# A change to a kernel

A Trainium2 kernel in Tile for eight cores. Each change is traced through the code before it is run; then its result is given, and at the end why.

## The inputs

From the reference program:

~~~python
D_MODEL = 1024
BATCH = 1
SEQ = 512
DEPTH = 1
HEAD_DIM = 64
N_FOX_HEADS = 8
N_DIL_HEADS = 8
FOX_WIDTH = N_FOX_HEADS * HEAD_DIM
DIL_WIDTH = N_DIL_HEADS * HEAD_DIM
MIX_WIDTH = FOX_WIDTH + DIL_WIDTH
IN_WIDTH = 3 * FOX_WIDTH + N_FOX_HEADS + 3 * DIL_WIDTH
DILATION_PATTERNS = ((128, 1), (512, 4), (2048, 16))
Q_BLOCK = 128
RMS_EPS = 1e-6
NEG_INF = -1e30
PEER_HEADS = 8
PEER_NKEYS = 128
PEER_EXPERTS = PEER_NKEYS * PEER_NKEYS
PEER_TOPK = 16
PEER_QDIM = 256
PEER_HALF = PEER_QDIM // 2
PEER_CHUNK = 128
kernel_name = "hybrid_fox_dilated_peer_block"
_drawn_inputs = setup_float32
def setup_float32(seed: int = 0) -> dict:
    key = jax.random.key(0)
    ks = jax.random.split(key, 14)
    f32 = jnp.float32
    sd = D_MODEL ** -0.5
    x = jax.random.normal(ks[0], (BATCH, SEQ, D_MODEL), f32)
    norm1_g = 1.0 + 0.05 * jax.random.normal(ks[1], (DEPTH, D_MODEL), f32)
    w_in = jnp.concatenate([
        sd * jax.random.normal(ks[2], (DEPTH, D_MODEL, 3 * FOX_WIDTH), f32),
        0.1 * sd * jax.random.normal(ks[3], (DEPTH, D_MODEL, N_FOX_HEADS), f32),
        sd * jax.random.normal(ks[4], (DEPTH, D_MODEL, 3 * DIL_WIDTH), f32),
    ], axis=-1)
    b_forget = 3.0 + 0.1 * jax.random.normal(ks[5], (DEPTH, N_FOX_HEADS), f32)
    w_out = MIX_WIDTH ** -0.5 * jax.random.normal(ks[6], (DEPTH, MIX_WIDTH, D_MODEL), f32)
    norm2_g = 1.0 + 0.05 * jax.random.normal(ks[7], (DEPTH, D_MODEL), f32)
    peer_wq = sd * jax.random.normal(ks[8], (DEPTH, D_MODEL, PEER_HEADS * PEER_QDIM), f32)
    peer_subkeys = PEER_HALF ** -0.5 * jax.random.normal(ks[9], (DEPTH, PEER_HEADS, 2, PEER_NKEYS, PEER_HALF), f32)
    peer_u = sd * jax.random.normal(ks[10], (DEPTH, PEER_EXPERTS, D_MODEL), f32)
    peer_v = (PEER_HEADS ** -0.5) * jax.random.normal(ks[11], (DEPTH, PEER_EXPERTS, D_MODEL), f32)
    normf_g = 1.0 + 0.05 * jax.random.normal(ks[12], (D_MODEL,), f32)
    return {"x": x, "norm1_g": norm1_g, "w_in": w_in, "b_forget": b_forget, "w_out": w_out,
            "norm2_g": norm2_g, "peer_wq": peer_wq, "peer_subkeys": peer_subkeys,
            "peer_u": peer_u, "peer_v": peer_v, "normf_g": normf_g}
def setup_float32(seed=0):
    import zlib
    import numpy as np
    out = dict(_drawn_inputs(seed))
    spreads = {}
    factors = {'b_forget': 23.76}
    for name, (base, spread) in spreads.items():
        noise = np.random.default_rng([zlib.crc32(name.encode()), seed]).standard_normal(out[name].shape)
        drawn = base * np.exp(spread * noise) if base else spread * noise
        out[name] = __import__('jax').numpy.asarray(drawn.astype(out[name].dtype))
    for name, factor in factors.items():
        out[name] = (out[name] * factor).astype(out[name].dtype)
    return out
def setup_inputs():
    return {k: jnp.asarray(v).astype(jnp.bfloat16) for k, v in setup_float32(0).items()}
~~~

## The kernel

This version passes the check below. Parts that the changes do not touch are left out, as marked.

~~~python
import contextlib
import numpy as np
import ml_dtypes
from concourse import bass, mybir
F32 = mybir.dt.float32
BF = mybir.dt.bfloat16
U32 = mybir.dt.uint32
ALU = mybir.AluOpType
ACTF = mybir.ActivationFunctionType
AX = mybir.AxisListType
GROUPS = [list(range(8))]
ALL = ("core_a", "core_b", "hbm")
EPS = 1e-6
BIG = 1e30
def input_shard_spec():
    return {
        "b_forget": (None, ALL),
        "peer_wq": (None, None, ALL),
        "peer_subkeys": (None, ALL, None, None, None),
        "peer_u": (None, ALL, None),
        "peer_v": (None, ALL, None),
    }
def _dil_tables():
    dist = 384 + np.arange(128)[:, None] - np.arange(512)[None, :]
    mult = ((dist <= 128).astype(np.int32) + (dist % 4 == 0) + (dist % 16 == 0)) * (dist >= 0)
    out = np.empty((8, 128, 512), np.float32)
    for h in range(8):
        bias = np.log(np.maximum(mult, 1)) - 2.0 ** (-(h + 1)) * dist
        out[h] = -np.where(mult > 0, bias, -BIG)
    return out.reshape(8 * 128, 512)
def kernel(tc, ins, outs):
# ... lines 32 to 36 left out
    iot8 = np.tile(np.repeat(np.arange(128), 8), (128, 1))
# ... lines 38 to 41 left out
    cf = np.tile(np.arange(128), (128, 2)).astype(np.uint32).view(np.float32)
# ... lines 43 to 52 left out
    with tc.sbuf_pool(name="const", bufs=1) as cp, tc.sbuf_pool(name="big", bufs=1) as bp, \
            tc.sbuf_pool(name="work", bufs=2) as wp, tc.sbuf_pool(name="ov", bufs=1) as ov, \
            tc.psum_pool(name="pst", bufs=2) as pst, tc.psum_pool(name="psa", bufs=3) as psa, tc.psum_pool(name="psu", bufs=1) as psu, \
            tc.psum_pool(name="psb", bufs=2) as psb:
        nc.scalar.preload_act_table_set("natural_log_exp_and_others")
        xs = [ov.tile([128, 2, 1024], BF, name=f"x_sb{h}", offset=32768 + 4096 * h) for h in range(2)]
        cbf_sb = cp.tile([128, 512], BF, name="cbf_sb")
        def load_x(t):
            nc.sync.dma_start(out=xs[t // 2][:, t % 2, :], in_=x[128 * t:128 * (t + 1), :])
# ... lines 62 to 66 left out
        grows = cp.tile([8, 128], BF, name="grows")
        nc.gpsimd.dma_start(out=grows[0:8, :], in_=ins["norm1_g"][0].rearrange("(o p) -> o p", p=128))
        g2row = cp.tile([1, 1024], BF, name="g2row")
        nc.gpsimd.dma_start(out=g2row[:], in_=ins["norm2_g"][0:1, :])
        g2p = cp.tile([1, 1024], BF, name="g2p")
# ... lines 72 to 74 left out
        bfor_b = cp.tile([128, 1], BF, name="bfor_b")
        nc.gpsimd.dma_start(out=bfor_b[:], in_=ins["b_forget"][0:1, :].broadcast_to([128, 1]))
        bfor = cp.tile([128, 1], F32, name="bfor")
        nc.gpsimd.tensor_copy(bfor[:], bfor_b[:])
        sel32 = cp.tile([128, 128], F32, name="sel32")
        w_sb = ov.tile([128, 8, 385], BF, name="w_sb", offset=57344)
        def load_w(i, c0, n):
            nc.sync.dma_start(out=w_sb[:, :, i:i + n],
                              in_=w_in[:, bass.ds(sp * n + c0, n)].rearrange("(o p) c -> p o c", p=128))
# ... lines 84 to 88 left out
        dil_sb = cp.tile([128, 512], F32, name="dil_sb")
# ... lines 90 to 92 left out
        wo_sb = ov.tile([128, 8, 1024], BF, name="wo_sb", offset=98304)
# ... lines 94 to 98 left out
        xos = [bp.tile([32, 1024], BF, name=f"xo_sb{h}") for h in range(2)]
# ... lines 100 to 102 left out
        u_sb = [ov.tile([128, 16, 256], BF, name=f"u_sb{b}", offset=8192 * b) for b in range(4)]
        wq_sb = bp.tile([128, 8, 256], BF, name="wq_sb")
        sk_sb = bp.tile([128, 2, 128], BF, name="sk_sb")
        cf_sb = cp.tile([128, 256], F32, name="cf_sb")
        iotau_sb = cf_sb[:].bitcast(U32).rearrange("p (a b) -> p a b", a=2)
        gfb = cp.tile([16, 1024], BF, name="gfb")
        iota_sb = cp.tile([128, 128, 8], BF, name="iota_sb")
        def load_u(lo, hi, hold=None):
            for b in range(lo, hi):
                if hold is not None:
                    nc.gpsimd.tensor_copy(u_sb[b // 2][0:1, 8 * (b % 2), 0:1], hold)
                for g in range(4):
                    nc.sync.dma_start(out=u_sb[b // 2][32 * g:32 * g + 32, 8 * (b % 2):8 * (b % 2) + 8, :],
                                      in_=u_loc[256 * b:256 * (b + 1), 256 * g:256 * g + 256].rearrange(
                                          "(e j) w -> j e w", j=32))
        epsc = cp.tile([128, 1], F32, name="epsc")
        nc.vector.memset(epsc[:], EPS)
        warm = cp.tile([128, 512], BF, name="warm")
        nc.vector.memset(warm[:], 0.0)
        def warm_up(n, after=None):
            wps = psa.tile([128, 512], F32, name="wps", tag="psa")
            for _ in range(n):
                with (tc.issue_after(after.ins) if after is not None else contextlib.nullcontext()):
                    last = nc.tensor.matmul(wps[:], lhsT=warm[:, 0:128], rhs=warm[:], start=True, stop=True)
            return last
        warm_up(9)
        def pin(after):
            return tc.issue_after(after.ins) if after is not None else contextlib.nullcontext()
        def rms_rstd(dst, ssq, n):
            nc.scalar.activation(dst, ssq, ACTF.Ln, bias=epsc[0:n, :], scale=1.0 / 1024)
            nc.scalar.activation(dst, dst, ACTF.Exp, scale=-0.5)
        def norm1(h):
            xn = ov.tile([128, 2, 1024], BF, name=f"xn{h}", offset=40960 + 4096 * h)
            tps = [(psb if h and d else psa).tile([128, 4, 2, 128], BF, name="tp", tag="psb" if h and d else "psa")
                   for d in range(2)]
            for tl in range(2):
                xt = xs[h][:, tl, :]
                junk = ov.tile([128, 1024], BF, name="junk", offset=65536 + 2048 * (2 * h + tl))
                ss = cp.tile([128, 2], F32, name=f"ss{h}{tl}")
                rstd = cp.tile([128, 1], F32, name=f"rstd{h}{tl}")
                nc.scalar.activation(junk[:, 0:512], xt[:, 0:512], ACTF.Square, accum_out=ss[:, 0:1])
                nc.vector.tensor_tensor_reduce(out=junk[:, 512:1024], in0=xt[:, 512:1024], in1=xt[:, 512:1024],
                                               scale=1.0, scalar=0.0, op0=ALU.mult, op1=ALU.add,
                                               accum_out=ss[:, 1:2])
                nc.vector.tensor_tensor(out=ss[:, 0:1], in0=ss[:, 0:1], in1=ss[:, 1:2], op=ALU.add)
# ... lines 148 to 151 left out
            return tps
        def evac_g(dst, ps, d, act):
            if act:
                return nc.scalar.activation(dst, ps, ACTF.Copy, scale=gT[:, d:d + 1])
            else:
                return nc.vector.tensor_scalar(out=dst, in0=ps, scalar1=gT[:, d:d + 1], scalar2=None, op0=ALU.mult)
        xnTs = [ov.tile([128, 8, 256], BF, name=f"xnT{h}", offset=49152 + 4096 * h) for h in range(2)]
        def evac1(h, tps):
            for d in range(8):
                evac_g(xnTs[h][:, d, :], tps[d // 4][:, d % 4].rearrange("p t c -> p (t c)"), d, d // 4)
        qTs = [bp.tile([128, 256], BF, name=f"qT{h}") for h in range(2)]
        kTs = [bp.tile([128, 256], BF, name=f"kT{h}") for h in range(2)]
        def proj_qk(h, i, dst, after=None):
            pool, tag = (pst, "pst") if (h, i) == (0, 0) else (psb, "psb")
            ps = pool.tile([128, 256], F32, name="ps_qk", tag=tag)
            with pin(after):
                for d in range(8):
                    nc.tensor.matmul(ps[:], lhsT=w_sb[:, d, 128 * i:128 * i + 128], rhs=xnTs[h][:, d, :],
                                     start=(d == 0), stop=(d == 7))
            if h == 1:
                nc.scalar.activation(dst[:], ps[:], ACTF.Copy, scale=-0.125 if i == 0 else 1.0)
            elif i == 0:
                nc.vector.tensor_scalar(out=dst[:], in0=ps[:], scalar1=-0.125, scalar2=None, op0=ALU.mult)
            else:
                nc.vector.tensor_copy(dst[:], ps[:])
        cb = cp.tile([128, 512], F32, name="cb")
        def forget(h, after=None):
            z_ps = (psa if h else psu).tile([128, 256], F32, name="z_ps", tag="psa" if h else "psu")
# ... lines 180 to 182 left out
            az = wp.tile([128, 256], F32, name="az", bufs=1)
            zm = wp.tile([128, 256], F32, name="zm", bufs=1)
            nc.scalar.activation(az[:], z_ps[:], ACTF.Abs, bias=bfor[:])
            with pin(after):
                nc.vector.tensor_scalar(out=zm[:], in0=z_ps[:], scalar1=bfor[:], scalar2=0.0, op0=ALU.add, op1=ALU.min)
            nc.scalar.activation(az[:], az[:], ACTF.Exp, scale=-1.0)
            lnz = nc.scalar.activation(az[:], az[:], ACTF.Ln, bias=1.0)
            with pin(after):
                nc.vector.tensor_tensor_scan(out=cb[:, 256 * h:256 * h + 256], data0=zm[:], data1=az[:],
                                           initial=cb[:, 255:256] if h else 0.0, op0=ALU.add,
                                           op1=ALU.subtract)
            return lastz, lnz
        vaug = bp.tile([128, 4, 2, 65], BF, name="vaug")
        nc.gpsimd.memset(vaug[:, :, :, 64:65], 1.0)
        def proj_v(ts, pool, tag, copy, after=None):
            n = len(ts)
            v_ps = pool.tile([128, n, 128], F32, name="v_ps", tag=tag)
            with pin(after):
                for k, t in enumerate(ts):
                    for d in range(8):
                        last = nc.tensor.matmul(v_ps[:, k, :], lhsT=xnTs[t // 2][:, d, 128 * (t % 2):128 * (t % 2) + 128],
                                                rhs=w_sb[:, d, 256:384], start=(d == 0), stop=(d == 7))
            copy(vaug[:, ts[0]:ts[0] + n, :, 0:64], v_ps[:].rearrange("p t (a b) -> p t a b", a=2))
            return last
        def scores(qb, hd, after=None):
            W = 128 * (qb + 1)
            pr = slice(64 * hd, 64 * hd + 64)
            s_ps = psa.tile([128, 512], F32, name="s_ps", tag="psa")
            lq = qTs[qb // 2][pr, 128 * (qb % 2):128 * (qb % 2) + 128]
            with pin(after):
                if qb > 1:
                    nc.tensor.matmul(s_ps[:, 0:256], lhsT=lq, rhs=kTs[0][pr, :], start=True, stop=True)
                k0 = 256 * (qb // 2)
                last = nc.tensor.matmul(s_ps[:, k0:W], lhsT=lq, rhs=kTs[qb // 2][pr, 0:W - k0], start=True,
                                        stop=(hd == 1))
                if hd == 0:
                    last = nc.tensor.matmul(s_ps[:, W - 128:W], lhsT=ident, rhs=mask_sb, start=False, stop=True)
            return s_ps, last
        os_ = [bp.tile([128, 2, 128], BF, name=f"o_sb{h}") for h in range(2)]
        lastexp = [None]
        lastred = [None]
        def att_p(qb, hd, s_ps, after=None, afterv=None):
            W = 128 * (qb + 1)
            s_sb = wp.tile([128, 512], F32, name="s_sb", bufs=3)
            nm = wp.tile([128, 1], F32, name="nm", bufs=4)
            bias = cb[:, 0:W] if hd == 0 else dil_sb[:, 512 - W:512]
            with pin(afterv):
                lastred[0] = nc.vector.tensor_tensor_reduce(out=s_sb[:, 0:W], in0=s_ps[:, 0:W], in1=bias, scale=1.0, scalar=3e38,
                                               op0=ALU.add, op1=ALU.min, accum_out=nm[:])
            p_sb = wp.tile([128, 512], BF, name="p_sb", bufs=4)
            with pin(after):
                lastexp[0] = nc.scalar.activation(p_sb[:, 0:W], s_sb[:, 0:W], ACTF.Exp, bias=nm[:], scale=-1.0)
            return p_sb
        def att_t(qb, p_sb, after=None, afterc=None):
            W = 128 * (qb + 1)
            pt_ps = pst.tile([128, 512], BF, name="pt_ps", tag="pst")
            with pin(after):
                for kb in range(qb + 1):
                    last = nc.tensor.transpose(pt_ps[:, 128 * kb:128 * kb + 128], p_sb[:, 128 * kb:128 * kb + 128],
                                               ident)
            pT = wp.tile([128, 512], BF, name="pT", bufs=3)
            with pin(afterc):
                nc.vector.tensor_copy(pT[:, 0:W], pt_ps[:, 0:W])
            return pT, last
        def att_o(qb, hd, pT, o_ps, after=None):
            with pin(after):
                for kb in range(qb + 1):
                    last = nc.tensor.matmul(o_ps[:, qb % 2, hd, :], lhsT=pT[:, 128 * kb:128 * kb + 128],
                                            rhs=vaug[:, kb, hd, :], start=(kb == 0), stop=(kb == qb))
            return last
        def att_z(h, o_ps, after=None):
            rz = wp.tile([128, 2, 2, 1], F32, name="rz", bufs=2)
            with pin(after):
                nc.vector.reciprocal(rz[:], o_ps[:, :, :, 64:65])
            return nc.vector.tensor_tensor(out=os_[h][:].rearrange("p t (a b) -> p t a b", a=2), in0=o_ps[:, :, :, 0:64],
                                    in1=rz[:].broadcast_to([128, 2, 2, 64]), op=ALU.mult)
        mxs = [ov.tile([16, 8, 2, 128], BF, name=f"mx{h}", offset=40960 + 4096 * h) for h in range(2)]
        xgs = [ov.tile([128, 2, 1024], BF, name=f"xg{h}", offset=49152 + 4096 * h) for h in range(2)]
        hs = [bp.tile([128, 256], F32, name=f"h_sb{h}") for h in range(2)]
        xn2s = [bp.tile([32, 1024], BF, name=f"xn2{h}") for h in range(2)]
        def e1(h):
            mx = mxs[h]
            with tc.collective(replica_groups=GROUPS, shared_outs=[mx[:]], sems=1, stream=f"e1{h}") as cc:
                inc = cc.remote_dma_broadcast_einops(mx[:], os_[h][:], remote_sem=cc.sems[0],
                                                     rearrange="R (S p) t h -> S p R t h")
                cc.wait_inc(cc.sems[0], inc, acquire=[mx[:]])
        lastmt = [None]
        def mix_t(h, after=None):
            mt_ps = pst.tile([128, 8, 2, 16], BF, name="mt_ps", tag="pst")
            with pin(after):
                for r in range(8):
                    for t in range(2):
                        last = nc.tensor.transpose(mt_ps[:, r, t, :], mxs[h][:, r, t, :], ident[0:16, 0:16])
            mT = bp.tile([128, 8, 32], BF, name=f"mT{h}")
            lastmt[0] = (nc.scalar.copy if h else nc.vector.tensor_copy)(mT[:], mt_ps[:].rearrange("p r t q -> p r (t q)"))
            return mT, last
        def out_proj(h, mT, after=None):
            hp = [psb.tile([128, 256], F32, name="h_ps", tag="psb") for n in range(2)]
            with pin(after):
                for c in range(4):
                    nc.tensor.matmul(hp[c // 2][32 * c:32 * c + 32, :], lhsT=ident[0:32, 0:32],
                                     rhs=xos[h][:, 256 * c:256 * c + 256], start=True, stop=False)
                for r in range(8):
                    for c in range(4):
                        lastp = nc.tensor.matmul(hp[c // 2][32 * c:32 * c + 32, :], lhsT=mT[:, r, :],
                                                 rhs=wo_sb[:, r, 256 * c:256 * c + 256], start=False, stop=(r == 7))
            return hp, lastp
        def norm2(h, hp, lastp, later=None, afterv=None):
            junk2 = wp.tile([128, 256], BF, name="junk2", bufs=1)
            sq = cp.tile([128, 1], F32, name=f"sq{h}")
            for n in range(2):
                pr = slice(64 * n, 64 * n + 64)
                nc.scalar.activation(junk2[pr, :], hp[n][pr, :], ACTF.Square, accum_out=sq[pr, :])
            sq_ps = pst.tile([128, 1], F32, name="sq_ps", tag="pst")
            if later:
                lastp = later(lastp)
            with tc.issue_after(lastp.ins):
                lastp = nc.tensor.matmul(sq_ps[:], lhsT=sel32[:], rhs=sq[:], start=True, stop=True)
            rstd2 = cp.tile([128, 1], F32, name=f"rstd2{h}")
            rms_rstd(rstd2[:], sq_ps[:], 128)
            for c in range(4):
                pr = slice(32 * c, 32 * c + 32)
                dst = xn2s[h][:].rearrange("p (c b g j) -> p g c b j", c=4, b=2, g=4)[:, c]
                src = hp[c // 2][pr, :].rearrange("p (c j b) -> p c b j", c=4, b=2)
                if c > 1:
                    aft1 = nc.scalar.activation(dst, src, ACTF.Copy, scale=rstd2[pr, :])
                else:
                    with pin(afterv):
                        aft0 = nc.vector.tensor_scalar(out=dst, in0=src, scalar1=rstd2[pr, :],
                                                       scalar2=None, op0=ALU.mult)
            return lastp, aft0, aft1
        lasth = [None]
        def keep_h(h, hp, aft):
            with tc.issue_after(aft.ins):
                nc.scalar.copy(hs[h][0:64, :], hp[0][0:64, :])
                lasth[0] = nc.scalar.copy(hs[h][64:128, :], hp[1][64:128, :])
        def e2(h):
            xg = xgs[h]
            with tc.collective(replica_groups=GROUPS, shared_outs=[xg[:]], sems=1, stream=f"e2{h}") as cc:
                inc = cc.remote_dma_broadcast_einops(xg[:], xn2s[h][:], remote_sem=cc.sems[0],
                                                     repeat="R (t p) d -> S (R p) t d", sizes={"t": 2})
                cc.wait_inc(cc.sems[0], inc, acquire=[xg[:]])
        xTs = [bp.tile([128, 8, 256], BF, name=f"xT{h}") for h in range(2)]
        lastev = [None, None]
        def tok_t(h, after=None):
            with pin(after):
                for dd in range(4):
                    pool, tag = (psb, "psb") if (dd > 1) != (h == 1) else (psa, "psa")
                    tp = pool.tile([128, 2, 2, 128], BF, name="tp", tag=tag)
                    for e in range(2):
                        d = 2 * dd + e
                        for t in range(2):
                            last = nc.tensor.transpose(tp[:, e, t, :], xgs[h][:, t, 128 * d:128 * d + 128], ident)
                    for e in range(2):
                        d = 2 * dd + e
                        lastev[dd % 2] = evac_g(xTs[h][:, d, :], tp[:, e].rearrange("p t c -> p (t c)"), d + 8, dd % 2)
            return last
        uT = ov.tile([128, 16, 4, 128, 2], BF, name="uT", offset=65536)
        def u_block(i, after=None):
            with pin(after):
                src = u_sb[i // 4][:, 4 * (i % 4):4 * (i % 4) + 4, :].rearrange("p e w -> p (e w)").bitcast(U32)
                dst = uT[:, i].rearrange("p c e b -> p (c e b)").bitcast(U32)
                last = nc.vector.transpose(out=dst.rearrange("p (c e k) -> p e c k", c=4, e=4),
                                    in_=src.rearrange("p (e c k) -> p e c k", e=4, c=4))
            return last
        tps = norm1(0)
        tps1 = norm1(1)
        gps = pst.tile([128, 8], BF, name="gps", tag="pst")
        nc.tensor.transpose(gps[:], grows[:], ident[0:8, 0:8])
        gT = cp.tile([128, 16], F32, name="gT")
        nc.vector.tensor_copy(gT[:, 0:8], gps[:])
        evac1(0, tps)
        evac1(1, tps1)
# ... lines 356 to 358 left out
        lastz, lnz = forget(0)
        sa = [scores(*ua[k], lastz)[0] for k in range(2)]
        proj_v([0, 1], psb, "psb", nc.scalar.copy)
        o_a = psu.tile([128, 2, 2, 65], F32, name="o_ps", tag="psu")
        pts = []
        for hd in (1, 0):
            pt_ps = pst.tile([128, 3, 128], BF, name="pt_ps", tag="pst")
            pts.append(pt_ps)
            for k in range(2):
                s_ps = sa[k] if hd else scores(1 - k, 0)[0]
                p_sb = att_p(1 - k, hd, s_ps, lnz)
                for kb in range(2 - k):
                    lastpt = nc.tensor.transpose(pt_ps[:, 2 * k + kb, :], p_sb[:, 128 * kb:128 * kb + 128], ident)
        for hd in (1, 0):
            pT = wp.tile([128, 512], BF, name="pT", bufs=3)
# ... lines 374 to 379 left out
        proj_qk(1, 0, qTs[1])
        sA, last = scores(3, 1)
        sB, last = scores(2, 1, last)
        e1(0)
        load_u(0, 1, os_[0][0:1, 0, 0:1])
        nc.gpsimd.tensor_copy(wq_sb[0:1, 0, 0:1], os_[0][0:1, 0, 0:1])
        for g in range(4):
            nc.sync.dma_start(out=wq_sb[32 * g:32 * g + 32].rearrange("j (c b) k -> j c (b k)", b=2),
                              in_=wq_loc[256 * g:256 * g + 256, :].rearrange("(c j b) k -> j c (b k)", c=4, b=2))
        load_u(1, 2, os_[0][0:1, 0, 0:1])
        o_b = psu.tile([128, 2, 2, 65], F32, name="o_ps", tag="psu")
        pA = att_p(3, 1, sA)
        mT, last = mix_t(0, last)
        pB = att_p(2, 1, sB, None, lastmt[0])
        last = proj_v([2], psa, "psa", nc.scalar.copy, last)
        hp, last = out_proj(0, mT, last)
        last = proj_v([3], psa, "psa", nc.scalar.copy, last)
        sC, last = scores(3, 0, last)
        ha = norm2(0, hp, last)
        gps2 = pst.tile([128, 8], F32, name="gps2", tag="pst")
        last = ha[0]
        for d in range(8):
            with pin(last):
                last = nc.tensor.matmul(gps2[:, d:d + 1], lhsT=g2p[:, 128 * d:128 * d + 128], rhs=ident[0:1, 0:1],
                                        start=True, stop=True)
        nc.scalar.copy(gT[:, 8:16], gps2[:])
        sD, last = scores(2, 0, last)
        pC = att_p(3, 0, sC, ha[2])
        pD = att_p(2, 0, sD)
        keep_h(0, hp, lastexp[0])
        tA, last = att_t(3, pA, last)
        tB, last = att_t(2, pB, last)
        last = warm_up(2, last)
        tC, last = att_t(3, pC, last)
        last = att_o(3, 1, tA, o_b, last)
        last = att_o(2, 1, tB, o_b, last)
        tD, last = att_t(2, pD, last)
        last = att_o(3, 0, tC, o_b, last)
        last = lasta = att_o(2, 0, tD, o_b, last)
        e2(0)
        nc.gpsimd.tensor_copy(sk_sb[0:1, 0, 0:1], xn2s[0][0:1, 1023:1024])
        nc.sync.dma_start(out=sk_sb[:], in_=sk_loc.rearrange("h k d -> k h d"))
        nc.gpsimd.tensor_copy(cf_sb[0:1, 0:1], xn2s[0][0:1, 1023:1024])
        nc.sync.dma_start(out=cf_sb[:], in_=c_f[:, :])
        load_u(2, 3, xn2s[0][0:1, 1023:1024])
        v_sb = [ov.tile([128, 4, 1024], BF, name=f"v_sb{b}", offset=8192 * b) for b in range(4)]
        def load_v(b):
            nc.gpsimd.tensor_copy(v_sb[b][0:1, 0, 0:1], xTs[1][0:1, 0, 0:1] if b < 2 else rts[1][0:1, 1, 47:48])
            nc.sync.dma_start(out=v_sb[b][:], in_=v_loc[512 * b:512 * (b + 1), :].rearrange("(i p) d -> p i d", p=128))
        rects = [(0, 1, 16), (1, 1, 8), (2, 2, 5), (4, 4, 3), (8, 8, 1)]
        NC_ = sum(n * b for _, n, b in rects)
        rrs = []
        rts = []
        def route_q(half, q2, p, after=None, ds=range(8), ps=None):
            pool, tag = (pst, "pst") if p else (psu, "psu") if half else (psa, "psa")
            if ps is None:
                ps = pool.tile([128, 256], F32, name="ps_q2", tag=tag)
            with pin(after):
                for d in ds:
                    last = nc.tensor.matmul(ps[:], lhsT=wq_sb[:, d, 128 * p:128 * p + 128], rhs=xTs[half][:, d, :],
                                            start=(d == 0), stop=(d == 7))
            if 7 not in ds:
                return last, ps
            nc.scalar.copy(q2[:, p, :], ps[:])
            return last
        def route_s(half, q2, after):
            s_ps = pst.tile([128, 2, 2, 128], F32, name="sc_ps", tag="pst")
            with pin(after):
                for t in range(2):
                    for p in range(2):
                        last = nc.tensor.matmul(s_ps[:, t, p, :], lhsT=q2[:, p, 128 * t:128 * t + 128],
                                                rhs=skT[:, p, :], start=True, stop=True)
            return s_ps, last
        def route(half, s_ps, after=None, aftere=None, afterx=None, fill=None):
            vals = bp.tile([128, 2, 2, 16], F32, name="vals", bufs=2)
            for t in range(2):
                pk = wp.tile([128, 2, 128], F32, name="pk")
                with pin(after):
                    nc.vector.scalar_tensor_tensor(out=pk[:].bitcast(U32), in0=s_ps[:, t].bitcast(U32),
                                                   scalar=0xFFFFFF80, in1=iotau_sb, op0=ALU.bitwise_and,
                                                   op1=ALU.bitwise_or)
                for p in range(2):
                    with pin(afterx if t and p else None):
                        nc.vector.max(out=vals[:, t, p, 0:8], in_=pk[:, p, :])
                    pk2 = wp.tile([128, 128], F32, name="pk2")
                    nc.vector.match_replace(out=pk2[:], in_to_replace=vals[:, t, p, 0:8], in_values=pk[:, p, :],
                                            imm_value=-3e38)
                    lastm = nc.vector.max(out=vals[:, t, p, 8:16], in_=pk2[:])
            idx = bp.tile([128, 2, 2, 16], U32, name="idx", bufs=2)
            if fill:
                with pin(lastm):
                    after = u_block(fill[0])
                after = u_block(fill[0] + 1, after)
            with pin(after):
              nc.vector.tensor_scalar(out=idx[:], in0=vals[:].bitcast(U32), scalar1=127, scalar2=None,
                                    op0=ALU.bitwise_and)
            nc.vector.tensor_scalar(out=idx[:, :, 0, :], in0=idx[:, :, 0, :], scalar1=7, scalar2=None,
                                    op0=ALU.logical_shift_left)
            dv = bp.tile([128, 2, 2, 16], F32, name="dv", bufs=2)
            nc.vector.tensor_tensor(out=dv[:], in0=vals[:], in1=vals[:, :, :, 0:1].broadcast_to([128, 2, 2, 16]),
                                    op=ALU.subtract)
            nc.vector.tensor_scalar(out=dv[:, :, 0, :], in0=dv[:, :, 0, :], scalar1=-0.015625, scalar2=None,
                                    op0=ALU.add)
            cd = bp.tile([128, 2, NC_], F32, name="cd", bufs=2)
            ci = bp.tile([128, 2, NC_], U32, name="ci", bufs=2)
            o = 0
            for a0, n, b in rects:
                src_a = dv[:, :, 0, a0:a0 + n].unsqueeze(3).broadcast_to([128, 2, n, b])
                src_b = dv[:, :, 1, 0:b].unsqueeze(2).broadcast_to([128, 2, n, b])
                ia = idx[:, :, 0, a0:a0 + n].unsqueeze(3).broadcast_to([128, 2, n, b])
                ib = idx[:, :, 1, 0:b].unsqueeze(2).broadcast_to([128, 2, n, b])
                dsti = slice(o, o + n * b)
                nc.vector.tensor_tensor(out=cd[:, :, dsti].rearrange("p t (a b) -> p t a b", a=n), in0=src_a,
                                        in1=src_b, op=ALU.add)
                nc.vector.tensor_tensor(out=ci[:, :, dsti].rearrange("p t (a b) -> p t a b", a=n), in0=ia,
                                        in1=ib, op=ALU.bitwise_or)
                o += n * b
            lastc = nc.vector.scalar_tensor_tensor(out=cd[:].bitcast(U32), in0=cd[:].bitcast(U32), scalar=0xFFFFC000,
                                           in1=ci[:], op0=ALU.bitwise_and, op1=ALU.bitwise_or)
            top = bp.tile([128, 2, 16], F32, name="top", bufs=2)
            after = None
            if fill:
                after = u_block(fill[1] + 1, u_block(fill[1], lastc))
            for t in range(2):
                with pin(after):
                    nc.vector.max(out=top[:, t, 0:8], in_=cd[:, t, :])
                cd2 = wp.tile([128, NC_], F32, name="cd2")
                nc.vector.match_replace(out=cd2[:], in_to_replace=top[:, t, 0:8], in_values=cd[:, t, :],
                                        imm_value=-3e38)
                lastt = nc.vector.max(out=top[:, t, 8:16], in_=cd2[:])
            ge = bp.tile([128, 2, 16], F32, name="ge", bufs=2)
            gz = bp.tile([128, 2], F32, name="gz", bufs=2)
            with pin(aftere):
                lastg = nc.scalar.activation(ge[:], top[:], ACTF.Exp)
            ids = bp.tile([128, 2, 2, 16], U32, name="ids", bufs=2)
            nc.vector.tensor_scalar(out=ids[:, 0], in0=top[:].bitcast(U32), scalar1=7, scalar2=127,
                                    op0=ALU.logical_shift_right, op1=ALU.bitwise_and)
            nc.vector.tensor_scalar(out=ids[:, 1], in0=top[:].bitcast(U32), scalar1=127, scalar2=None,
                                    op0=ALU.bitwise_and)
            rt = bp.tile([128, 2, 48], BF, name="rt", bufs=2)
            nc.vector.tensor_copy(rt[:, :, 0:32].rearrange("p t (j k) -> p j t k", j=2), ids[:])
            rts.append(rt)
            if half == 0:
                route_z(0, ge, gz, rt)
            else:
                later.append(lambda: route_z(1, ge, gz, rt))
            return lastg, lastt
        later = []
        def route_z(half, ge, gz, rt):
            nc.vector.tensor_reduce(out=gz[:], in_=ge[:], axis=AX.X, op=ALU.add)
            nc.vector.reciprocal(gz[:], gz[:])
            nc.vector.tensor_tensor(out=rt[:, :, 32:48], in0=ge[:], in1=gz[:].unsqueeze(2).broadcast_to([128, 2, 16]),
                                    op=ALU.mult)
            rr = bp.tile([16, 8, 2, 48], BF, name="rr", bufs=2)
            with tc.collective(replica_groups=GROUPS, shared_outs=[rr[:]], sems=1, stream=f"e3{half}") as cc:
                inc = cc.remote_dma_broadcast_einops(rr[:], rt[:], remote_sem=cc.sems[0],
                                                     rearrange="R (S q) t f -> S q R t f")
                cc.wait_inc(cc.sems[0], inc, acquire=[rr[:]])
            rrs.append(rr)
        aTs = [ov.tile([128, 16, 256], BF, name=f"aT{h}", offset=32768 + 8192 * h) for h in range(2)]
        def hid_mm(h, i, after=None):
            pool, tag = (psb, "psb") if (h, i) == (0, 6) else (psa, "psa")
            ps = pool.tile([128, 2, 256], F32, name="hid_ps", tag=tag)
            with pin(after):
                for e in range(2):
                    for d in range(8):
                        last = nc.tensor.matmul(ps[:, e, :], lhsT=uT[:, i + e, d // 2, :, d % 2], rhs=xTs[h][:, d, :],
                                                start=(d == 0), stop=(d == 7))
            return ps, last
        def hid_g(h, i, ps, after=None):
            with pin(after):
                return nc.scalar.activation(aTs[h][:, i:i + 2, :], ps[:], ACTF.Gelu)
        def hid(h, i, after=None, afterg=None):
            ps, last = hid_mm(h, i, after)
            return last, hid_g(h, i, ps, afterg)
        grs = []
        ros = []
        def gates_ro(half, after):
            rr = rrs[half]
            ro_ps = pst.tile([128, 3, 2, 16], BF, name="ro_ps", tag="pst")
            rc = bp.tile([16, 2, 3, 8, 16], BF, name="rc", bufs=2)
# ... lines 561 to 567 left out
            ro = bp.tile([128, 3, 32], BF, name="ro", bufs=2)
            nc.scalar.copy(ro[:], ro_ps[:].rearrange("p j t q -> p j (t q)"))
            ros.append(ro)
            return last
        gTs = []
        def gates_oh(half, q, after=None):
            ro = ros[half]
            oh = wp.tile([128, 2, 128, 8], BF, name="oh", bufs=3)
            def bc(j):
                return ro[:, j, 8 * q:8 * q + 8].unsqueeze(1).broadcast_to([128, 128, 8])
            with pin(after):
                nc.vector.tensor_tensor(out=oh[:, 0], in0=iota_sb[:], in1=bc(0), op=ALU.is_equal)
                nc.vector.tensor_tensor(out=oh[:, 1], in0=iota_sb[:], in1=bc(1), op=ALU.is_equal)
            return oh, nc.vector.tensor_tensor(out=oh[:, 1], in0=oh[:, 1], in1=bc(2), op=ALU.mult)
        def gates_mm(half, q, oh, after=None):
            if q == 0:
                gTs.append(ov.tile([128, 8, 16, 32], BF, name=f"gT_sb{half}", offset=49152 + 8192 * half))
            for g in range(2):
                g_ps = psb.tile([128, 4, 128], F32, name="g_ps", tag="psb")
# ... lines 587 to 591 left out
                t0 = 8 * q + 4 * g
                nc.scalar.copy(gTs[half][:, :, :, t0:t0 + 4].rearrange("p s i t -> p t (s i)"), g_ps[:])
            return after
        def e4(half):
            if half == 0:
                grs.extend(ov.tile([128, 8, 16, 32], BF, name=f"gr{h}", offset=98304 + 8192 * h) for h in range(2))
            gr = grs[half]
            with tc.collective(replica_groups=GROUPS, shared_outs=[gr[:]], sems=1, stream=f"e4{half}") as cc:
                inc = cc.remote_dma_broadcast_einops(gr[:], gTs[half][:], remote_sem=cc.sems[0],
                                                     rearrange="R p S i t -> S p R i t")
                cc.wait_inc(cc.sems[0], inc, acquire=[gr[:]])
            return gr
        def weigh(half, gr, after):
            with pin(after):
                for i in range(16):
                    a = aTs[half][:, i, :].rearrange("p (t s q) -> p t s q", t=2, s=8)
                    last = nc.vector.tensor_tensor(out=a, in0=a, in1=gr[:, :, i, :].rearrange("p s (t q) -> p t s q", t=2),
                                                   op=ALU.mult)
            return last
        zb = att_z(1, o_b)
        e1(1)
        load_u(3, 6, os_[1][0:1, 0, 0:1])
        last = tok_t(0, lasta)
        ul = lastev[0]
        for i in range(2):
            ul = u_block(i, ul)
        skT = bp.tile([128, 2, 128], BF, name="skT")
        skp = pst.tile([128, 2, 128], BF, name="skp", tag="pst")
        for p in range(2):
            with pin(last):
                last = nc.tensor.transpose(skp[:, p, :], sk_sb[:, p, :], ident)
        with pin(ul):
            ul = nc.vector.tensor_copy(skT[:], skp[:])
        for i in range(2, 6):
            ul = u_block(i, ul)
        q2a = bp.tile([128, 2, 256], BF, name="q2", bufs=2)
        last = route_q(0, q2a, 0, last)
        mT, last = mix_t(1, last)
        last, q2p = route_q(0, q2a, 1, last, range(4))
        hp, last = out_proj(1, mT, last)
        h0 = []
        def fill0(after):
            after = route_q(0, q2a, 1, after, range(4, 8), q2p)
            return after
        hb = norm2(1, hp, last, fill0, ul)
        keep_h(1, hp, hb[2])
        e2(1)
        nc.gpsimd.tensor_copy(iota_sb[0:1, 0, 0:1], xn2s[1][0:1, 1023:1024])
        nc.sync.dma_start(out=iota_sb[:], in_=c_iota[:, :].rearrange("p (c t) -> p c t", t=8))
        nc.sync.dma_start(out=gfb[:], in_=ins["normf_g"][:].unsqueeze(0).broadcast_to([16, 1024]))
        load_u(6, 8, xn2s[1][0:1, 1023:1024])
        h0, last = hid_mm(0, 0, hb[0])
        sc, last = route_s(0, q2a, last)
        h1, last = hid_mm(0, 2, last)
        last = tok_t(1, last)
        gl = hid_g(0, 0, h0, lasth[0])
        gl = hid_g(0, 2, h1, gl)
        q2b = bp.tile([128, 2, 256], BF, name="q2", bufs=2)
        last = route_q(1, q2b, 0, last)
        last = route_q(1, q2b, 1, last)
        last, gl = hid(0, 4, last, gl)
        gea, rtt = route(0, sc, ul, gl, lastev[0], (6, 8))
        sc, last = route_s(1, q2b, last)
        ul = rtt
        for i in range(10, 16):
            ul = u_block(i, ul)
        for k in range(3, 8):
            last, gl = hid(0, 2 * k, last, gea)
            if k == 7:
                last = gates_ro(0, last)
        last, gl = hid(1, 0, last, gl)
        gea, rtt = route(1, sc, ul, gl)
        oh0, vl = gates_oh(0, 0, rtt)
        oh1, vl = gates_oh(0, 1, vl)
        later[0]()
        for b in range(4):
            load_v(b)
        last = hid(1, 2, last, gea)[0]
        last = gates_mm(0, 0, oh0, last)
        oh0, vl = gates_oh(0, 2, vl)
        last = hid(1, 4, last, gea)[0]
        last = gates_mm(0, 1, oh1, last)
        oh1, vl = gates_oh(0, 3, vl)
        last = hid(1, 6, last, gea)[0]
        last = gates_mm(0, 2, oh0, last)
        last = gates_ro(1, last)
        oh0, vl = gates_oh(1, 0, vl)
        last = hid(1, 8, last, gea)[0]
        last = gates_mm(0, 3, oh1, last)
        gr0 = e4(0)
        oh1, vl = gates_oh(1, 1, vl)
        last = hid(1, 10, last, gea)[0]
        last = gates_mm(1, 0, oh0, last)
        last = hid(1, 12, last, gea)[0]
        last = gates_mm(1, 1, oh1, last)
        last, lastg = hid(1, 14, last, gea)
        oh0, vl = gates_oh(1, 2, vl)
        last = gates_mm(1, 2, oh0, last)
        vl = weigh(0, gr0, vl)
        h16s = []
        def load_h16(h):
            h16s.append(ov.tile([16, 2, 1024], F32, name=f"h16{h}", offset=49152 + 8192 * h))
            for t in range(2):
                for c in range(4):
                    p0 = 32 * c + 16 * t
                    nc.sync.dma_start(out=h16s[h][:, t, 256 * c:256 * c + 256], in_=hs[h][p0:p0 + 16, :])
# ... lines 698 to 701 left out
        pes = [ov.tile([128, 1024], BF, name=f"pe_sb{t}", offset=65536 + 8192 * t) for t in range(4)]
        rss = [ov.tile([128, 1024], BF, name=f"rs{t}", offset=67584 + 8192 * t) for t in range(4)]
        hfs, hgs = [], []
        ssfs = [cp.tile([16, 3], F32, name=f"ssf{t}") for t in range(4)]
        def expert_out(t, n, after=None):
            cs = slice(cuts[t][n], cuts[t][n + 1])
            w = cs.stop - cs.start
            ps = psa.tile([128, 512], F32, name="pe_ps", tag="psa")
            with pin(after):
                for i in range(16):
                    last = nc.tensor.matmul(ps[:, 0:w], lhsT=aTs[t // 2][:, i, 128 * (t % 2):128 * (t % 2) + 128],
                                            rhs=v_sb[i // 4][:, i % 4, cs], start=(i == 0), stop=(i == 15))
            nc.scalar.copy(pes[t][:, cs], ps[:, 0:w])
            with tc.collective(replica_groups=GROUPS, shared_outs=[rss[t][:, cs]], sems=1, stream=f"e5{t}{n}") as cc:
                inc = cc.remote_dma_broadcast_einops(rss[t][:, cs], pes[t][:, cs], remote_sem=cc.sems[0],
# ... lines 717 to 719 left out
        def residual(t, n, after):
            cs = slice(cuts[t][n], cuts[t][n + 1])
            w = cs.stop - cs.start
            pool, tag = (pst, "pst") if n == 1 else (psu, "psu")
            rd = pool.tile([128, 512], F32, name="rd_ps", tag=tag)
            with pin(after):
                last = nc.tensor.matmul(rd[0:16, 0:w], lhsT=sel32[0:16, 0:16], rhs=h16s[t // 2][:, t % 2, cs], start=True, stop=False)
            return rd, last
        bsums = [cp.tile([16, 1], F32, name=f"bsum{t}") for t in range(4)]
        def mean_in(t):
            if len(cuts[t]) == 4:
                nc.vector.tensor_tensor(out=ssfs[t][:, 0:1], in0=ssfs[t][:, 0:1], in1=ssfs[t][:, 1:2], op=ALU.add)
            return nc.vector.tensor_scalar(out=bsums[t][:], in0=ssfs[t][:, 0:1], scalar1=1.0 / 1024, scalar2=EPS,
                                           op0=ALU.mult, op1=ALU.add)
        def reduce_in(t, n, after, rd=None):
            cs = slice(cuts[t][n], cuts[t][n + 1])
            w = cs.stop - cs.start
            jf = wp.tile([16, 512], BF, name="jf")
            if rd is not None:
                with pin(after):
                    last = nc.tensor.matmul(rd[0:16, 0:w], lhsT=sel_sb[:, 0:16], rhs=rss[t][:, cs], start=False,
                                            stop=True)
                nc.scalar.activation(jf[:, 0:w], rd[0:16, 0:w], ACTF.Square, accum_out=ssfs[t][:, n:n + 1])
                if n == 1:
                    after = mean_in(t)
                with (pin(after) if n == 1 else contextlib.nullcontext()):
                    nc.vector.tensor_tensor(out=hgs[t][:, cs], in0=rd[0:16, 0:w], in1=gfb[:, cs], op=ALU.mult)
                return last
            rd = psb.tile([128, 512], F32, name="rd_ps", tag="psb")
# ... lines 749 to 753 left out
            for c in range(4):
                cc_ = slice(cs.start + q * c, cs.start + q * c + q)
                nc.vector.tensor_tensor(out=hfs[t][:, cc_], in0=rd[32 * c:32 * c + 16, 0:q], in1=h16s[t // 2][:, t % 2, cc_],
                                        op=ALU.add)
            nc.scalar.activation(jf[:, 0:w], hfs[t][:, cs], ACTF.Square, accum_out=ssfs[t][:, n:n + 1])
            nc.vector.tensor_tensor(out=hgs[t][:, cs], in0=hfs[t][:, cs], in1=gfb[:, cs], op=ALU.mult)
            return last
        def finish_tile(t):
            rf = wp.tile([16, 1], F32, name="rf")
# ... lines 763 to 765 left out
            bsum = bsums[t]
            nc.scalar.activation(rf[:], ssfs[t][:, n:n + 1], ACTF.Ln, bias=bsum[:], scale=1.0 / 1024)
            nc.scalar.activation(rf[:], rf[:], ACTF.Exp, scale=-0.5)
            of = ov.tile([16, 1024], BF, name="of", offset=69632 + 8192 * t)
            cut = 1024 if t == 2 else 640
            nc.vector.tensor_scalar(out=of[:, 0:cut], in0=hgs[t][:, 0:cut], scalar1=rf[:], scalar2=None, op0=ALU.mult)
            if cut < 1024:
                nc.scalar.activation(of[:, cut:1024], hgs[t][:, cut:1024], ACTF.Copy, scale=rf[:])
            og = ov.tile([128, 1024], BF, name="og", offset=71680 + 8192 * t)
            with tc.collective(replica_groups=GROUPS, shared_outs=[og[:]], sems=1, stream=f"e6{t}") as cc:
# ... lines 776 to 779 left out
        for t in range(4):
            last = expert_out(t, 0, last)
            if t == 0:
# ... lines 783 to 787 left out
                for k in range(4):
                    hfs.append(ov.tile([16, 1024], F32, name=f"hf{k}", offset=98304 + 8192 * (k % 2)))
                    hgs.append(ov.tile([16, 1024], F32, name=f"hg{k}", offset=102400 + 8192 * (k % 2)))
# ... lines 791 to 796 left out
        last = reduce_in(3, 0, last)
        last = expert_out(3, 2, last)
        rd2, last = residual(3, 2, last)
        rd1, last = residual(3, 1, last)
        last = reduce_in(3, 1, last, rd1)
# ... lines 802 to 804 left out
~~~

## The check

Each version is built for the chip and then run in the instruction-level simulator with its race detector on. The run must end, and the outputs must be finite and agree with the reference within bounds. A version can fail by a data race, a semaphore race, a deadlock, NaN or inf, wrong values, a read of memory that it has not written, or a refusal by the build. The simulator fills memory that was never written with NaN and refuses most reads of bytes that still belong to an earlier tile. Tile gives a tile its slot at its first write; tiles of one tag take their slots in the order in which the code first writes them, while other ready work may be reordered; a deadlock over slots is found when the kernel is built.

## Change 1, to the kernel above

~~~diff
--- before.py
+++ after.py
@@ -229,10 +229,12 @@
             with pin(afterv):
                 lastred[0] = nc.vector.tensor_tensor_reduce(out=s_sb[:, 0:W], in0=s_ps[:, 0:W], in1=bias, scale=1.0, scalar=3e38,
                                                op0=ALU.add, op1=ALU.min, accum_out=nm[:])
-            p_sb = wp.tile([128, 512], BF, name="p_sb", bufs=4)
-            with pin(after):
-                lastexp[0] = nc.scalar.activation(p_sb[:, 0:W], s_sb[:, 0:W], ACTF.Exp, bias=nm[:], scale=-1.0)
-            return p_sb
+            def finish(after):
+                p_sb = wp.tile([128, 512], BF, name="p_sb", bufs=4)
+                with pin(after):
+                    lastexp[0] = nc.scalar.activation(p_sb[:, 0:W], s_sb[:, 0:W], ACTF.Exp, bias=nm[:], scale=-1.0)
+                return p_sb
+            return (lambda: finish(after())) if callable(after) else finish(after)
         def att_t(qb, p_sb, after=None, afterc=None):
             W = 128 * (qb + 1)
             pt_ps = pst.tile([128, 512], BF, name="pt_ps", tag="pst")
@@ -393,22 +395,23 @@
         pB = att_p(2, 1, sB, None, lastmt[0])
         last = proj_v([2], psa, "psa", nc.scalar.copy, last)
         hp, last = out_proj(0, mT, last)
-        last = proj_v([3], psa, "psa", nc.scalar.copy, last)
         sC, last = scores(3, 0, last)
+        pC = att_p(3, 0, sC, lambda: ha[2])
+        tA, last = att_t(3, pA, last)
         ha = norm2(0, hp, last)
+        pC = pC()
+        last = proj_v([3], psa, "psa", nc.scalar.copy, ha[0])
+        sD, last = scores(2, 0, last)
+        pD = att_p(2, 0, sD, None, ha[1])
+        keep_h(0, hp, lastexp[0])
+        tB, last = att_t(2, pB, last)
         gps2 = pst.tile([128, 8], F32, name="gps2", tag="pst")
-        last = ha[0]
         for d in range(8):
             with pin(last):
                 last = nc.tensor.matmul(gps2[:, d:d + 1], lhsT=g2p[:, 128 * d:128 * d + 128], rhs=ident[0:1, 0:1],
                                         start=True, stop=True)
-        nc.scalar.copy(gT[:, 8:16], gps2[:])
-        sD, last = scores(2, 0, last)
-        pC = att_p(3, 0, sC, ha[2])
-        pD = att_p(2, 0, sD)
-        keep_h(0, hp, lastexp[0])
-        tA, last = att_t(3, pA, last)
-        tB, last = att_t(2, pB, last)
+        with pin(lastexp[0]):
+            nc.scalar.copy(gT[:, 8:16], gps2[:])
         last = warm_up(2, last)
         tC, last = att_t(3, pC, last)
         last = att_o(3, 1, tA, o_b, last)
@@ -467,9 +470,9 @@
                     lastm = nc.vector.max(out=vals[:, t, p, 8:16], in_=pk2[:])
             idx = bp.tile([128, 2, 2, 16], U32, name="idx", bufs=2)
             if fill:
-                with pin(lastm):
-                    after = u_block(fill[0])
-                after = u_block(fill[0] + 1, after)
+                after = lastm
+                for i in fill[0]:
+                    after = u_block(i, after)
             with pin(after):
               nc.vector.tensor_scalar(out=idx[:], in0=vals[:].bitcast(U32), scalar1=127, scalar2=None,
                                     op0=ALU.bitwise_and)
@@ -499,7 +502,9 @@
             top = bp.tile([128, 2, 16], F32, name="top", bufs=2)
             after = None
             if fill:
-                after = u_block(fill[1] + 1, u_block(fill[1], lastc))
+                after = lastc
+                for i in fill[1]:
+                    after = u_block(i, after)
             for t in range(2):
                 with pin(after):
                     nc.vector.max(out=top[:, t, 0:8], in_=cd[:, t, :])
@@ -537,11 +542,12 @@
                 cc.wait_inc(cc.sems[0], inc, acquire=[rr[:]])
             rrs.append(rr)
         aTs = [ov.tile([128, 16, 256], BF, name=f"aT{h}", offset=32768 + 8192 * h) for h in range(2)]
-        def hid_mm(h, i, after=None):
+        def hid_mm(h, i, after=None, es=(0, 1), ps=None):
             pool, tag = (psb, "psb") if (h, i) == (0, 6) else (psa, "psa")
-            ps = pool.tile([128, 2, 256], F32, name="hid_ps", tag=tag)
-            with pin(after):
-                for e in range(2):
+            if ps is None:
+                ps = pool.tile([128, 2, 256], F32, name="hid_ps", tag=tag)
+            with pin(after):
+                for e in es:
                     for d in range(8):
                         last = nc.tensor.matmul(ps[:, e, :], lhsT=uT[:, i + e, d // 2, :, d % 2], rhs=xTs[h][:, d, :],
                                                 start=(d == 0), stop=(d == 7))
@@ -612,26 +618,25 @@
         e1(1)
         load_u(3, 6, os_[1][0:1, 0, 0:1])
         last = tok_t(0, lasta)
-        ul = lastev[0]
-        for i in range(2):
-            ul = u_block(i, ul)
         skT = bp.tile([128, 2, 128], BF, name="skT")
         skp = pst.tile([128, 2, 128], BF, name="skp", tag="pst")
         for p in range(2):
             with pin(last):
                 last = nc.tensor.transpose(skp[:, p, :], sk_sb[:, p, :], ident)
-        with pin(ul):
+        with pin(lastev[0]):
             ul = nc.vector.tensor_copy(skT[:], skp[:])
-        for i in range(2, 6):
+        for i in range(4):
             ul = u_block(i, ul)
         q2a = bp.tile([128, 2, 256], BF, name="q2", bufs=2)
         last = route_q(0, q2a, 0, last)
+        last = route_q(0, q2a, 1, last)
         mT, last = mix_t(1, last)
-        last, q2p = route_q(0, q2a, 1, last, range(4))
+        sc, last = route_s(0, q2a, last)
         hp, last = out_proj(1, mT, last)
         h0 = []
         def fill0(after):
-            after = route_q(0, q2a, 1, after, range(4, 8), q2p)
+            ps, after = hid_mm(0, 0, after, (0,))
+            h0.append(ps)
             return after
         hb = norm2(1, hp, last, fill0, ul)
         keep_h(1, hp, hb[2])
@@ -640,8 +645,7 @@
         nc.sync.dma_start(out=iota_sb[:], in_=c_iota[:, :].rearrange("p (c t) -> p c t", t=8))
         nc.sync.dma_start(out=gfb[:], in_=ins["normf_g"][:].unsqueeze(0).broadcast_to([16, 1024]))
         load_u(6, 8, xn2s[1][0:1, 1023:1024])
-        h0, last = hid_mm(0, 0, hb[0])
-        sc, last = route_s(0, q2a, last)
+        h0, last = hid_mm(0, 0, hb[0], (1,), h0[0])
         h1, last = hid_mm(0, 2, last)
         last = tok_t(1, last)
         gl = hid_g(0, 0, h0, lasth[0])
@@ -650,7 +654,7 @@
         last = route_q(1, q2b, 0, last)
         last = route_q(1, q2b, 1, last)
         last, gl = hid(0, 4, last, gl)
-        gea, rtt = route(0, sc, ul, gl, lastev[0], (6, 8))
+        gea, rtt = route(0, sc, ul, gl, lastev[0], (range(4, 8), (8, 9)))
         sc, last = route_s(1, q2b, last)
         ul = rtt
         for i in range(10, 16):
~~~

### Trace

1. The diff, hunk by hunk.
- `att_p`: the Exp and the `p_sb` tile move into `finish`. A callable `after` returns a lambda to be called later.
- Middle block: `proj_v([3])`, `scores`, `att_t`, `norm2` and the `gps2` matmuls are reordered (tags psa, pst, `p_sb`, `s_sb`). The `gT[:, 8:16]` copy gains a pin.
- `route`: `fill[0]` and `fill[1]` become iterables of block numbers.
- `hid_mm`: gains `es` and `ps`, so one psa bank can be filled by two calls.
- Second block: `u_block` runs over `range(4)` in place of 0 to 5. `route_q(0, q2a, 1)` is whole again, `route_s(0)` moves ahead of `out_proj(1)`, and `fill0` issues the e=0 half of `hid_mm(0, 0)`.
- Route call: `fill` becomes `(range(4, 8), (8, 9))`.

2. `att_p`. For pC the call is `att_p(3, 0, sC, lambda: ha[2])`. The reduce is traced at once, and `pC = pC()` runs after `ha = norm2(0, hp, last)`, so `ha` is bound when the lambda is evaluated. `s_sb` and `nm` are held in the closure. `s_sb` has 3 slots: pA, pB and pC fill them, and pD needs the slot of pA, which the Exp of pA frees. `p_sb` has 4 slots, and pA to pD replace the four of the first query blocks, all consumed by the earlier transposes. The other callers pass instruction objects or None, as `lnz` is. Nothing is stuck here.

3. Could psa (3 banks) lock up? First writes run sA, sB, v_ps for [2], sC, v_ps for [3], sD, then `wps`. sC needs the bank of sA, freed by the pA reduce. v_ps for [3] needs that of sB, freed by the pB reduce, which is pinned to `lastmt[0]`, a DVE copy of transposes already issued. sD needs the [2] bank, freed by a ScalarE copy. `wps` needs that of sC, freed by the pC reduce, which has no pin. Each release precedes its user without a loop.

4. Could pst (2 banks) lock up? First writes run mt, pt for tA, `sq_ps`, pt for tB, `gps2`, pt for tC, pt for tD. `sq_ps` needs mt released by the `mT` copy, which `out_proj` needs anyway. tB needs a bank freed by the tA copy or by the Ln on `sq_ps`. `gps2` is read by a copy pinned to `lastexp[0]`, the Exp of pD. That Exp needs sD and the pD reduce, pinned to `ha[1]`; none of them needs tC or tD. The four pT tiles use 3 slots, and tD's copy takes one freed by `att_o` calls issued earlier in the PE chain. No cycle appears.

5. PE order in the middle block. `att_t(3, pA, last)` follows `scores(3, 0)`, `norm2` issues the `sq_ps` matmul after it, and `proj_v([3])` is pinned to `ha[0]`, that matmul. `vaug` block 3 is still written before `att_o(3, 1, ...)`. `gT[:, 8:16]` is written before `tok_t(0, lasta)` reads `d + 8`. Both reads have their writer traced first.

6. `hid_mm` halves. `fill0` appends `ps` from `hid_mm(0, 0, after, (0,))`, and the later call passes `(1,)` and `h0[0]`. `hid_mm` returns `(ps, last)`, matching `ps, after = ...`. The e=0 group ends with `stop=(d == 7)` before e=1 starts. By the Trainium skill on PSUM, `first_mm` clears bits over the bank, not data, and the halves use disjoint columns, so the e=0 sums stay. `norm2` calls `later(lastp)` and gets one instruction back. Legal and complete.

7. `route_s(0, q2a)` now precedes `out_proj(1)`. It reads `q2a` planes 0 and 1, both copied by the two `route_q` calls above, and `skT`, copied before. pst holds `sc_ps` until the DVE reads in `route(0)`, while the other bank serves `sq_ps`, the `ps_q2` of `q2b` and then `route_s(1)`. The reads of `sc_ps` wait on `ul`, that is `u_block(3)`, and on no later pst user. Sound.

8. Which blocks of `uT` are written, and when? Transposes in code order: `for i in range(4)` writes 0, 1, 2, 3. Within `route(0)`, `fill[0]` gives 4, 5, 6, 7 and `fill[1]`, the tuple `(8, 9)`, gives 8, 9. The last loop writes 10 to 15. All 16 are written once, so the set is complete. Is each one written before its reader?

9. Readers in code order: `hid_mm(0, 0)` reads 0 and 1; `hid_mm(0, 2)` reads 2 and 3; both are covered. Next stands `last, gl = hid(0, 4, last, gl)`, whose matmuls take `lhsT=uT[:, i + e, d // 2, :, d % 2]` with i = 4 and e = 0, 1, so blocks 4 and 5. The next line is `gea, rtt = route(0, sc, ul, gl, lastev[0], (range(4, 8), (8, 9)))`, which holds the first `u_block(4)` and `u_block(5)`. In the old code `for i in range(2, 6)` had written both long before.

10. Does Tile put the write first all the same? Dependencies follow the traced order: a read traced before a write becomes a write-after-read, so `u_block(4)` waits for the matmuls of `hid(0, 4)`. No pin places those matmuls after the transposes; their `after` is the last `route_q(1, q2b, 1)` matmul. The opposite order would contradict the tracked hazard.

11. What lies in those bytes? One block is 4 × 128 × 2 × 2 = 2048 bytes, so blocks 4 and 5 lie at 65536 + 8192 = 73728 up to 77824. `junk` covers 65536 to 73728 and `w_sb` ends at 57344 + 6160 = 63504; `wo_sb` starts at 98304. No printed earlier tile covers the range, though lines are left out. Either the bytes were never written, or they belong to an earlier tile. Both are a read that the simulator treats as unwritten or stale, and NaN through the sum and Gelu into `aTs[0]` would be only its consequence.

12. The remaining `hid(0, 2 * k)` calls for k = 3 to 7 read blocks 6 to 15, after `route(0)` and the 10 to 15 loop. These are in order.

13. Weighing: the slot chains, the lambda and the split bank hold. The read of `uT` blocks 4 and 5 ahead of their only writers is certain on every schedule. The forecast is a failure through a read of memory not yet written; NaN appearing as the reported form is the second possibility.

Verdict before the run: it reads memory that it has not written, or goes out of bounds (chance of passing: 3 in 100).

### Result

The version read memory that it had not written, or went out of bounds.

~~~text
concourse.bass_interp.WorkerFailure: Worker process crashed during simulation: 1 (exit code 1), 2 (exit code 1), 3 (exit code 1), 5 (exit code 1), 6 (exit code 1)
Worker 1 raised RuntimeError: Attempt to read data for sbuf tensor uT_207 (id: 51) accessed memory that's uninitialized
(The other workers' errors are in this exception's `raised`, and on stderr.)
~~~

## Trying a fix

Step 9 found this: the message's `uT_207` is `uT`, and blocks 4 and 5 are the ones `hid(0, 4)` reads before `route(0)` writes them. Those two transposes must return to the loop ahead of `norm2(1)`; `fill[0]` keeps 6 and 7.

~~~diff
--- before.py
+++ after.py
@@ -626,5 +626,5 @@
         with pin(lastev[0]):
             ul = nc.vector.tensor_copy(skT[:], skp[:])
-        for i in range(4):
+        for i in range(6):
             ul = u_block(i, ul)
         q2a = bp.tile([128, 2, 256], BF, name="q2", bufs=2)
@@ -655,5 +655,5 @@
         last = route_q(1, q2b, 1, last)
         last, gl = hid(0, 4, last, gl)
-        gea, rtt = route(0, sc, ul, gl, lastev[0], (range(4, 8), (8, 9)))
+        gea, rtt = route(0, sc, ul, gl, lastev[0], (range(6, 8), (8, 9)))
         sc, last = route_s(1, q2b, last)
         ul = rtt
~~~

Blocks 0 to 5 are now traced before `hid(0, 4)`, 6 to 9 inside `route(0)` and 10 to 15 after it, so all 16 are written once and before their readers. Their source is `u_sb[1]`, loaded by `load_u(2, 3)` well before. `ul` is `u_block(5)` again, as in the passing kernel, and no tile is added. The remaining risk is a race or value fault later in the run that the crash hid. Chance of passing: 88 in 100.

The patched version passed the check.

The run confirms that writing blocks 4 and 5 ahead of `hid(0, 4)` cures the fault; it was not run on a chip. The patch gives up moving those two transposes into `route(0)`: its fill is again 6 to 9, and the VectorE scaling in `norm2(1)` is pinned behind `u_block(5)`. "must return to the loop" is too strong: tracing `hid(0, 4)` after the fill would also supply the order.

## Why change 1 failed

The rule, from the code and the message, is that Tile orders a read after the writes traced before it, so no wait can put a later-traced write first. Before the change, `for i in range(2, 6)` had written both blocks ahead of the read.

A chip would compute wrong values too (not run): the code makes the matmuls read bytes that do not yet hold these blocks, which spoils `aTs[0]`.

The trace in hindsight. The forecast was right. Steps 9 and 10 decided it, and both hold. Step 11 left open whether the bytes were never written or belonged to an earlier tile, partly because lines are left out; the message says uninitialized. NaN, the second possibility in step 13, was not the form reported. The trace named no second fault, and the patched version passes with the reordered attention block, the split `hid_mm` and the early `route_s`, which supports steps 2 to 7.

To carry over. When a change moves a tile's block writes into a helper called later, list each block's writer and first reader in traced order; a complete set of written blocks does not show that each precedes its read.
